# A change to a kernel

A Trainium2 kernel in raw Bass. Each change is traced through the code before it is run; then its result is given, and at the end why.

## The inputs

From the reference program:

~~~python
D_MODEL = 1024
BATCH = 1
SEQ = 512
DEPTH = 2
DEC_BATCH = 8
DEC_SEQ = 8
PAST_LEN = 1024
PAGE_SIZE = 128
N_A = DEPTH // 2
N_B = DEPTH - N_A
A_HEADS = 8
A_DK = 128
A_DV = 128
A_QK = A_HEADS * A_DK
A_VD = A_HEADS * A_DV
QKV_W = 2 * A_QK + A_VD
A_IN = QKV_W + A_VD + 2 * A_HEADS
A_CONV = 4
A_CHUNK = 64
B_HEADS = 8
B_DH = 64
B_VD = 2 * B_DH
B_QD = 2 * B_HEADS * B_DH
B_KVD = B_QD + B_HEADS * B_VD
ROPE_THETA = 10000.0
Q_BLOCK = 128
D_FF = 2816
F_CONV = 3
EPS = 1e-6
kernel_name = 'yoco_gdn_diffattn_convffn_step'
_drawn_inputs = setup_inputs
def setup_inputs(seed: int = 0) -> dict:
    key = jax.random.key(seed)
    ks = iter(jax.random.split(key, 40))
    f32 = jnp.float32
    def nrm(shape, scale):
        return jax.random.normal(next(ks), shape, f32) * scale
    def gain(shape):
        return 1.0 + nrm(shape, 0.02)
    n_pages = PAST_LEN // PAGE_SIZE
    n_used = DEC_BATCH * n_pages
    n_pool = n_used + max(n_used // 4, 1)
    page_table = jax.random.permutation(next(ks), n_pool)[:n_used].reshape(
        DEC_BATCH, n_pages).astype(jnp.int32)
    A = jax.random.uniform(next(ks), (N_A, A_HEADS), f32, 1.0, 16.0)
    dt = jnp.exp(jax.random.uniform(next(ks), (N_A, A_HEADS), f32, math.log(1e-3), math.log(1e-1)))
    return {
        'x_prompt': nrm((BATCH, SEQ, D_MODEL), 1.0),
        'x_sample': nrm((DEC_BATCH, DEC_SEQ, D_MODEL), 1.0),
        'state_delta': nrm((N_A, DEC_BATCH, A_HEADS, A_DK, A_DV), 0.1),
        'state_dconv': nrm((N_A, DEC_BATCH, A_CONV - 1, QKV_W), 1.0),
        'state_fconv': nrm((DEPTH, DEC_BATCH, F_CONV - 1, D_FF), 1.0),
        'cache_k': nrm((n_pool, PAGE_SIZE, 2 * B_HEADS, B_DH), 1.0),
        'cache_v': nrm((n_pool, PAGE_SIZE, B_HEADS, B_VD), 1.0),
        'page_table': page_table,
        'a_norm': gain((N_A, D_MODEL)),
        'a_w_in': nrm((N_A, D_MODEL, A_IN), D_MODEL ** -0.5),
        'a_conv_w': nrm((N_A, A_CONV, QKV_W), A_CONV ** -0.5),
        'a_A_log': jnp.log(A),
        'a_dt_bias': dt + jnp.log(-jnp.expm1(-dt)),
        'a_o_gain': gain((N_A, A_DV)),
        'a_w_out': nrm((N_A, A_VD, D_MODEL), A_VD ** -0.5),
        'kv_norm': gain((D_MODEL,)),
        'w_kv': nrm((D_MODEL, B_KVD), D_MODEL ** -0.5),
        'b_norm': gain((N_B, D_MODEL)),
        'b_w_q': nrm((N_B, D_MODEL, B_QD), D_MODEL ** -0.5),
        'b_lambda': nrm((N_B, 4, B_DH), 0.1),
        'b_subln': gain((N_B, B_VD)),
        'b_w_out': nrm((N_B, B_HEADS * B_VD, D_MODEL), (B_HEADS * B_VD) ** -0.5),
        'f_norm': gain((DEPTH, D_MODEL)),
        'f_w_up': nrm((DEPTH, D_MODEL, 2 * D_FF), D_MODEL ** -0.5),
        'f_conv_w': nrm((DEPTH, F_CONV, D_FF), F_CONV ** -0.5),
        'f_w_down': nrm((DEPTH, D_FF, D_MODEL), D_FF ** -0.5),
        'final_norm': gain((D_MODEL,)),
    }
def setup_inputs(seed=0):
    import zlib
    import numpy as np
    out = dict(_drawn_inputs(seed))
    spreads = {}
    factors = {'a_o_gain': 3.75, 'kv_norm': 2.85, 'b_norm': 5.566, 'b_subln': 6.295, 'final_norm': 2.79}
    for name, (base, spread) in spreads.items():
        noise = np.random.default_rng([zlib.crc32(name.encode()), seed]).standard_normal(out[name].shape)
        drawn = base * np.exp(spread * noise) if base else spread * noise
        out[name] = __import__('jax').numpy.asarray(drawn.astype(out[name].dtype))
    for name, factor in factors.items():
        out[name] = (out[name] * factor).astype(out[name].dtype)
    return out
~~~

## The kernel

This version passes the check below. Parts that the changes do not touch are left out, as marked.

~~~python
from contextlib import ExitStack
import concourse.bass as bass
from concourse import mybir
F32 = mybir.dt.float32
FR = mybir.dt.float32r
I32 = mybir.dt.int32
ALU = mybir.AluOpType
ACT = mybir.ActivationFunctionType
AX = mybir.AxisListType
P = 128
D = 1024
KB = D // P
SEQ = 512
NS = 8
TS = 8
ST = NS * TS
T = SEQ + ST
HALF = T // 2
TD = T + ST
NT = SEQ // P
H = 8
# ... lines 22 to 26 left out
FF = 2816
NF = FF // P
# ... lines 29 to 34 stand in the diff
SF = CF - 1 + TS
LA = SEQ + CA - 1 + NS * SA
LF = SEQ + CF - 1 + NS * SF
RA = NS * (CA - 1) + CA
RF = NS * (CF - 1) + CF
TA = (NS + 1) * (CA - 1)
# ... lines 41 to 47 stand in the diff
C_CAUSAL = 1424
C_NEW = 1552
# ... lines 50 to 52 left out
C_END = 2706
O_BASE = 16512
# ... lines 55 to 58 left out
O_C = O_RB + T
O_SM = O_C + 2720
O_S = O_SM + 1100
O_NT = O_S + H * P
O_W = O_NT + 2 * KB * TD
O_R = O_W + 12288
END = 53144
def yoco_step(nc, io):
# ... lines 67 to 73 left out
    with ctx:
        placed = {}
        def place(off, n, dtype):
            assert off + n <= END, (off, n)
            before = off % 8
            if (off, n, dtype) not in placed:
                placed[off, n, dtype] = nc.alloc_sbuf_tensor_at(
                    f"{'r' if dtype is FR else 'f'}{off}_{n}", [P, before + n], dtype,
                    offset=O_BASE + 4 * (off - before))
            return placed[off, n, dtype][:, before:before + n]
        pages = nc.alloc_sbuf_tensor_at("pages", [1, NS * NPG], I32, offset=O_BASE + 4 * END)
        PS = ctx.enter_context(nc.psum_tensor("PS", [P, 8, 512], F32))
        def sem(name):
            return ctx.enter_context(nc.semaphore(name))
# ... lines 88 to 98 left out
        def at(off, *shape):
            n = size(shape)
            return shaped(place(off, n, F32), shape)
        def at_r(off, *shape):
            n = size(shape)
            return shaped(place(off, n, FR), shape)
        def as_f(off, *shape):
            n = size(shape)
            return shaped(place(off, n, FR).bitcast(F32), shape)
# ... lines 108 to 112 left out
        C = at(O_C, C_END)
        ident, ones = C[:, C_ID:C_ID + P], C[:, C_ONE:C_ONE + P]
        S = at(O_S, H, P)
        sm = [O_SM]
        def small(*shape):
            v = at(sm[0], *shape)
            n = 1
            for s in shape:
                n *= s
            sm[0] += n
            assert sm[0] <= O_S
            return v
# ... lines 125 to 132 left out
        sp1, sp2, sp3 = small(NT + 1, H), small(NT + 1, H), small(NT + 1, H)
        betaS, gateS = small(4), small(4)
        rt = small(NT + 1)
        lamv = at(O_R + 14000, 4, 64)
        lamt = at(O_R + 14256, 2, 64)
        lams = small(2)
        lame = small(2)
        nlam = small(1)
        rowc = small(1)
        gx16 = small(4, 16)
# ... lines 143 to 150 stand in the diff
                self.n = n
                if raw is None:
                    raw = off
                else:
                    off -= n * w
                self.raw = [at(raw + i * w, KB, cols) for i in range(n)]
                self.raw2 = [at(raw + i * w, w) for i in range(n)]
                self.hi = [at_r(off + (n + 2 * i) * w, KB, cols) for i in range(n)]
                self.lo = [at_r(off + (n + 2 * i + 1) * w, KB, cols) for i in range(n)]
                self.hi2 = [at_r(off + (n + 2 * i) * w, w) for i in range(n)]
                self.lo2 = [at_r(off + (n + 2 * i + 1) * w, w) for i in range(n)]
                self.hi_f = [as_f(off + (n + 2 * i) * w, w) for i in range(n)]
# ... lines 163 to 168 left out
        X = at(oq, NT + 1, D)
# ... lines 170 to 189 left out
        o = O_R
        actH, actH_f, actL = at_r(o, 8, T), as_f(o, 8, T), at_r(o + 8 * T, 8, T); o += 16 * T
# ... lines 192 to 196 left out
        assert o <= O_R + 15862
        rowsF = at(O_R + 15862, FF)
# ... lines 199 to 227 stand in the diff
            "ld_c", "ld_x", "ld_g", "ld_ra", "ld_sm", "ld_ab", "ld_pt"))
        ld_in = [sem(f"ld_in{n}") for n in range(2)]
# ... lines 230 to 235 left out
        ld_kp = [sem(f"ld_kp{n}") for n in range(NPG)]
        ld_vp = [sem(f"ld_vp{n}") for n in range(NPG)]
        out_s, out_k = sem("out_s"), [sem("out_k0"), sem("out_k1")]
        out_rows = sem("out_rows")
# ... lines 240 to 266 left out
        s_gx, s_vexp, s_decay = sem("s_gx"), sem("s_vexp"), sem("s_decay")
        s_out = sem("s_out")
# ... lines 269 to 278 stand in the diff
        W_IN, W_WO, W_UP, W_KV = 0, [32, 120], [40, 128], 108
        X_A, X_Z, X_F, X_KV, X_O = 0, 8, [16, 40], 24, 32
        def one_of(i, n=1):
            return slice(i * n, (i + 1) * n) if isinstance(i, int) else bass.ds(i * n, n)
        def halves(bank):
            return PS[:, bank:bank + 2, 0:HALF]
        def two(v):
            return v.rearrange("p (a b) -> p a b", a=2)
        def bc(v, n):
            return v.unsqueeze(2).to_broadcast([v.shape[0], v.shape[1], n])
        def bu(v, n):
            return v.unsqueeze(1).to_broadcast([v.shape[0], n, v.shape[1]])
        def u4(v):
            return v.rearrange("p (u c) -> p u c", u=4)
        class Chain:
            def __init__(self, eng, s):
                self.eng, self.s, self.n, self.off = eng, s, 0, 0
            def link(self, ins):
                self.n += 1
                ins.then_inc(self.s, 1)
                self.eng.wait_ge(self.s, self.off + self.n)
            def enter(self, off):
                self.off, self.at = off, self.n
            def leave(self, per, count):
                assert self.n - self.at == per, (self.n - self.at, per)
                self.n, self.off = self.at + per * count, 0
# ... lines 305 to 310 left out
        def turns(groups):
            if len(groups) == 1:
                return [(r, groups[0]) for r in range(1, ROUNDS + 1)]
            first, second = groups
# ... lines 315 to 325 left out
        def _(sp):
# ... lines 327 to 380 left out
            def ffn(l):
# ... lines 382 to 413 left out
                sp.dma_start(p_fconv[l, 0], rowsF[0:CF - 1, :]).then_inc(out_rows, 16)
                sp.dma_start(s_fconv[l].rearrange("s r c -> (s r) c"), rowsF[CF - 1:TF, :]).then_inc(out_rows, 16)
# ... lines 416 to 418 left out
            def out_kv(n):
                c = n % 2
                for t in range(NT + 1):
                    rows = P if t < NT else ST
                    m = 5 * c + t
                    if n < 2:
                        sp.wait_ge(rope_done, m + 1)
                        src, s = tok[m % 2][0:rows, :], out_k[m % 2]
                        kd, sd = p_k, s_k
                    else:
                        sp.wait_ge(v_done, m + 1)
                        src, s = (Vp[:, t, c * 512:(c + 1) * 512] if t < NT else Vn[0:ST, c * 512:(c + 1) * 512]), out_s
                        kd, sd = p_v, s_v
                    dst = (kd[0].rearrange("t h d -> t (h d)")[t * P:(t + 1) * P, c * 512:(c + 1) * 512] if t < NT
                           else sd.rearrange("s t h d -> (s t) (h d)")[:, c * 512:(c + 1) * 512])
                    sp.dma_start(dst, src).then_inc(s, 16)
# ... lines 435 to 438 left out
                    out_kv((n - 3) // 2)
            sp.wait_ge(kv_mm, 30)
# ... lines 441 to 466 stand in the diff
                sp.wait_ge(yt_evac, t + 1)
                rows = P if t < NT else ST
                dst = y_prompt[0, t * P:(t + 1) * P, :] if t < NT else y_sample.rearrange("s t d -> (s t) d")
                sp.dma_start(dst, ytok[t % 2][0:rows, :]).then_inc(out_y[t % 2], 16)
            sp.wait_ge(out_y[0], 16 * 3)
            sp.wait_ge(out_y[1], 16 * 2)
            sp.wait_ge(out_rows, 16 * 6)
# ... lines 474 to 477 left out
        def _(pe):
            def mm(out, lhsT, rhs, start=True, stop=True):
                return nc.tensor.matmul(out, lhsT, rhs, start=start, stop=stop)
            def tr(out, in_, n=P):
                return nc.tensor.transpose(out, in_, ident[0:n, 0:n])
# ... lines 483 to 486 left out
            tr(PS[:, 0, 48:50], rowsH[0:2, 0:P], 2).then_inc(ct_done, 1)
# ... lines 488 to 492 left out
            for m in range(KB):
# ... lines 494 to 498 left out
                tr(PS[:, b + 1, 0:ST], X[0:ST, NT, m * P:(m + 1) * P], ST).then_inc(xt_done, 1)
# ... lines 500 to 591 left out
            def delta(groups, it, sample):
# ... lines 593 to 599 left out
                for r, g in turns(groups):
                    G = gA if g == 0 else gB
# ... lines 602 to 760 left out
            def kv_turn(r):
                rows = P if r % 5 < NT else ST
                pe.wait_ge(rope_done, r + 1)
                if r >= 2:
                    pe.wait_ge(kt_ev, r - 1)
# ... lines 766 to 789 left out
                            kv_turn({1: 4, 2: 9, 5: 14}[n])
# ... lines 791 to 900 stand in the diff
                    pe.wait_ge(hn_ln, H + m - 1)
# ... lines 902 to 905 left out
            channels3(4, woutB, W_WO[1], oh, ol, B_WO[1])
# ... lines 907 to 919 left out
        def _(dve):
            V = nc.vector
            ch = Chain(dve, dve_ch)
            link = ch.link
            def copy(out, in_):
                return V.tensor_copy(out, in_)
            def tt(out, a, b, op):
                return V.tensor_tensor(out, a, b, op)
# ... lines 928 to 1232 left out
            def rope(r, m, t, c):
# ... lines 1234 to 1251 left out
                tt(tok[r % 2][0:rows, :], ra[0:rows, :], rbb[0:rows, :], ALU.add).then_inc(rope_done, 1)
            for n in range(6):
                for q in (2 * n + 2, 2 * n + 3):
                    if q < 12:
                        gain_in(q)
                if n in (0, 1, 4, 5):
# ... lines 1258 to 1351 stand in the diff
                tt(ol[:, m, :], OT[:, m, :], oh_f[:, m, :], ALU.subtract).then_inc(xl_ready, 1)
            for m in range(H):
                dve.wait_ge(hn_rb, H + m + 1)
                V.scalar_tensor_tensor(OT[:, m, :], OT[:, m, :], hgT[:, 1:2], sqo[:, m, :], ALU.mult, ALU.mult
# ... lines 1356 to 1362 left out
            for t in range(NT + 1):
# ... lines 1364 to 1367 left out
                copy(two(ytok[t % 2][0:rows, :]), PS[0:rows, 2 + 2 * (t % 2):4 + 2 * (t % 2), :]).then_inc(yt_evac, 1)
        @block.scalar
        def _(act):
            A = nc.scalar
            ch = Chain(act, act_ch)
            link = ch.link
            def f(out, in_, func, **kw):
                return A.activation(out, in_, func, **kw)
            def copy(out, in_):
                return A.activation(out, in_, ACT.Copy)
# ... lines 1378 to 1442 left out
            def delta(groups, it, sample):
                for g in groups:
                    G = gA if g == 0 else gB
# ... lines 1446 to 1456 left out
                for r, g in turns(groups):
                    if r not in R_ACT:
                        continue
                    G = gA if g == 0 else gB
# ... lines 1461 to 1561 left out
            def turned(r):
                t, c = r % 5, (r // 5) % 2
                dst = KTp if r < 10 else QT
# ... lines 1565 to 1575 stand in the diff
                    act.wait_ge(ft_done, FT - 3 + 2 * n)
# ... lines 1577 to 1580 left out
            act.wait_ge(out_rows, 16 * 4)
            for n in range(6):
# ... lines 1583 to 1587 left out
                if n in (2, 3):
                    for t in range(NT + 1):
                        rows = P if t < NT else ST
                        act.wait_ge(kv_mm, 5 * n + t + 1)
                        c = slice((n - 2) * 512, (n - 1) * 512)
                        dst = Vp[:, t, c] if t < NT else Vn[0:ST, c]
                        A.activation(dst, PS[0:rows, t, :], ACT.Copy, scale=rt[0:rows, t:t + 1]).then_inc(v_done, 1)
# ... lines 1595 to 1597 left out
                if 2 * n + 3 < 12:
# ... lines 1599 to 1661 stand in the diff
                f(sqo[:, m, :], OT[:, m, :], ACT.Square).then_inc(hn_sq, 1)
            for m in range(H):
                act.wait_ge(hn_mm, H + m + 1)
                f(two(sqo[:, m, :]), halves(2 * (m % 2)), ACT.Ln, bias=eps, scale=1.0 / P).then_inc(hn_ln, 1)
            act.wait_ge(hn_ln, 2 * H)
            for m in range(H):
                f(sqo[:, m, :], sqo[:, m, :], ACT.Exp, scale=-0.5).then_inc(hn_rb, 1)
            for m in range(H):
                act.wait_ge(hn_out, H + m + 1)
                copy(oh[:, m, :], OT[:, m, :]).then_inc(xh_ready, 1)
# ... lines 1672 to 1675 left out
        def _(pool):
            G_ = nc.gpsimd
            ch = Chain(pool, pool_ch)
            link = ch.link
            def copy(out, in_):
                return G_.tensor_copy(out, in_)
            def mul(out, a, b):
                return G_.tensor_tensor(out, a, b, ALU.mult)
            def take_wait():
                link(mul(tick, eps, eps))
# ... lines 1686 to 1725 left out
            with pool.Fori(0, NQ // 2) as i:
                ch.enter(2 * i)
                for n in range(2):
# ... lines 1729 to 1732 left out
                    dst = tailA[:, bass.ds(2 * i + n, 1), :].rearrange("p a b -> p (a b)")
# ... lines 1734 to 1740 left out
            def delta(groups, it, sample):
                cp = C_SAMPLE if sample else C_PROMPT
                M = [C[:, cp + P * n:cp + P * (n + 1)] for n in range(4)]
                for g in groups:
                    G = gA if g == 0 else gB
# ... lines 1746 to 1751 left out
                    for s, hq in ((KS, H),):
# ... lines 1753 to 1755 left out
                        else:
                            src = qkvT[:, hq + 4 * g:hq + 4 * g + 4, bass.ds(it * P, P)]
                            dst = u4(G[:, s, :])
                        copy(dst, src).then_inc(stgP[g], 1)
                    mul(u4(G[:, GX, :]), bu(M[0], 4), bc(gt, P)).then_inc(stgP[g], 1)
                for r in R_POOL:
                    for g in groups:
                        G = gA if g == 0 else gB
# ... lines 1764 to 1811 left out
            def ffn(l):
# ... lines 1813 to 1815 left out
                def refill(i, n, t):
                    pool.wait_ge(w_hi, 4 * i + (W_UP[l] + t + n + 5))
                    G_.tensor_tensor(upW.lo2[n], upW.raw2[n], upW.hi_f[n], ALU.subtract).then_inc(w_lo, 1)
                for p in range(3):
                    with pool.Fori(0, NB[p] // 2) as i:
                        ch.enter(2 * i)
                        for n in range(2):
# ... lines 1823 to 1825 left out
                            take_wait()
                            dst = tailF[:, bass.ds(2 * i + (FB[p] + n), 1), :].rearrange("p a b -> p (a b)")
# ... lines 1828 to 1836 left out
                        ch.leave(2, NB[p] // 2)
# ... lines 1838 to 1841 left out
            for n in range(12):
                if n < 2:
                    pool.wait_ge(ft_done, FT - 2 + 2 * n)
# ... lines 1845 to 1878 stand in the diff
            ffn(1)
def constants():
# ... lines 1881 to 1924 left out
        args.append(nc.dram_tensor(name, a.shape, mybir.dt.from_np(a.dtype), kind="ExternalInput").ap())
# ... lines 1926 to 1928 left out
    for n, shape in enumerate(_OUTS):
# ... lines 1930 to 1933 left out
~~~

## The check

Each version is built for the chip and then run in the instruction-level simulator with its race detector on. The run must end, and the outputs must be finite and agree with the reference within bounds. A version can fail by a data race, a semaphore race, a deadlock, NaN or inf, wrong values, a read of memory that it has not written, or a refusal by the build. The simulator fills memory that was never written with NaN and refuses most reads of bytes that still belong to an earlier tile.

## Change 1, to the kernel above

~~~diff
--- before.py
+++ after.py
@@ -29,6 +29,7 @@
 PAST = 1024
 PAGE = 128
 NPG = PAST // PAGE
+KRING = 4
 EPS = 1e-6
 LAM_INIT = 0.8 - 0.6 * 0.7408182206817179
 SA = CA - 1 + TS
@@ -41,7 +42,7 @@
 TF = (NS + 1) * (CF - 1)
 FB, NB, FT = (0, 8, 16), (8, 8, 6), 2 * NF + 3 * KB
 TB = (0, 24, 48)
-DELTA_LINKS, DELTA_ACT, DELTA_POOL, PROMPT_LINKS = 28, 8, 8, 20
+DELTA_LINKS, DELTA_ACT, DELTA_POOL = 28, 8, 8
 C_ID, C_ONE, C_PROMPT, C_SAMPLE = 0, 128, 256, 768
 C_SAME = 1280
 C_SEQ16 = 1408
@@ -143,8 +144,8 @@
         egS = small(4, 16)
         taps = [small(RA) for _ in range(2)]
         gs = [[small(12), small(12), small(8), small(8), small(4), small(4), small(4)] for _ in range(2)]
-        mx, nmx, lsum, rl = small(4, 2), small(4, 2), small(4, 2), small(4, 2)
-        dmx, dnm, dl, drl = small(2), small(1), small(2), small(2)
+        nmx, lsum, rl, cmix = small(4, 2), small(4, 2), small(4, 2), small(4)
+        dnm, dl, drl = small(1), small(1), small(1)
         class Slots:
             def __init__(self, off, n, cols, raw=None):
                 w = KB * cols
@@ -199,29 +200,30 @@
         kvW = Slots(O_W, 2, 256)
         o = O_R
         KTp = at(o, H, SEQ); Vp = at(o + 4096, NT, D)
-        KT = at(o, H, PAST); woutB = Slots(o, 2, P); o += 8192
-        QT = at(o, H, T); oh, oh_f = at_r(o, H, T), as_f(o, H, T); o += H * T
-        OT = at(o, H, T); ol = at_r(o, H, T)
+        woutB = Slots(o, 2, P); o += 8192
+        QT = at(o, H, T); OT = at(o, H, T); ol = at_r(o, H, T)
+        o += H * T
+        oh, oh_f = at_r(o, H, T), as_f(o, H, T)
+        Kr = at(o, KRING, D)
+        QD, QD_all = at(o + KRING * D, 2, 144), at(o + KRING * D, 288)
+        sel = at(o + KRING * D + 288, ST)
         tok = [at(o, 512), at(o + 512, 512)]
         ra, rbb = at(o + 1024, 512), at(o + 1536, 512)
         cosr, sinr = at(o + 2048, NT + 1, 64), at(o + 2368, NT + 1, 64)
         o += H * T
         KTn = at(o, H, ST); o += H * ST
         Vn = at(o, D); o += D
-        Kr = at(O_NT + 4608, NPG, D)
-        Vr = at(O_NT + 12800, NPG, D)
         o = O_NT
-        QZ = at(o, NT, 2, P); o += 1024
+        KT = at(o, H, PAST); o += H * PAST
+        Vr = at(o, NPG, D); o += NPG * D
         Pm = [at(o + n * 1024, 2, 512) for n in range(2)]; o += 2048
         Am = [at(o + n * 512, 512) for n in range(2)]; o += 1024
+        dg = [at(o + n * P, P) for n in range(2)]; o += 256
+        Pd = at(o, PAST + ST); o += PAST + ST
+        PTd = at(o, NPG + 1, P); o += (NPG + 1) * P
+        Od = at(o, 2 * P); o += 256
+        assert o <= O_R
         ATm = [at(O_S + n * 512, 512) for n in range(2)]
-        om = [at(o + n * P, P) for n in range(2)]; o += 256
-        QD = at(O_NT, 2, 144)
-        QD_all = at(O_NT, 288)
-        Pd = at(O_NT + 1152, PAST + ST)
-        PTd = at(O_NT + 2304, NPG + 1, P)
-        sel = at(O_NT + 3456, ST)
-        Od = at(O_NT + 3584, 2 * P)
         sqo = at(O_NT + 4608, H, T)
         ytok = [at(O_R + n * D, D) for n in range(2)]
         ld_c, ld_x, ld_g, ld_ra, ld_sm, ld_ab, ld_pt = (sem(n) for n in (
@@ -269,10 +271,12 @@
         kv_mm, rope_read, rope_done, v_done, kt_tr, kt_ev = (sem(n) for n in (
             "kv_mm", "rope_read", "rope_done", "v_done", "kt_tr", "kt_ev"))
         lam_v, lam_e, lam_ok = sem("lam_v"), sem("lam_e"), sem("lam_ok")
-        pq, psc, pmx, pex, pam, pat, pae, ppv, pov, pot, poe = (sem(n) for n in (
-            "pq", "psc", "pmx", "pex", "pam", "pat", "pae", "ppv", "pov", "pot", "poe"))
-        k_tr, k_evD, k_evA, d_q, d_sc, d_mx, d_ex, d_pn, d_pt, d_pe, d_pv, d_o, d_ov, d_sel = (sem(n) for n in (
-            "k_tr", "k_evD", "k_evA", "d_q", "d_sc", "d_mx", "d_ex", "d_pn", "d_pt", "d_pe", "d_pv", "d_o", "d_ov", "d_sel"))
+        psc, pmx, pex, p_rl, pam, pdg, pat, pae, ppv, poe = (sem(n) for n in (
+            "psc", "pmx", "pex", "p_rl", "pam", "pdg", "pat", "pae", "ppv", "poe"))
+        k_tr, k_evD, k_evA, d_q, d_sc, d_mx, d_ex, d_pt, d_pe, d_pv, d_o, d_ov, d_sel = (sem(n) for n in (
+            "k_tr", "k_evD", "k_evA", "d_q", "d_sc", "d_mx", "d_ex", "d_pt", "d_pe", "d_pv", "d_o", "d_ov", "d_sel"))
+        K_BANK = (3, 7)
+        d_scores = PS.rearrange("p b n -> p (b n)")[:, 4 * 512:4 * 512 + PAST + ST]
         yt_done, yt_evac = sem("yt_done"), sem("yt_evac")
         B_IN, B_WO, B_DN = 0, [32, 48], [40, 56]
         M_WO = [32, 40]
@@ -441,26 +445,40 @@
             sp.wait_ge(kt_tr, 20)
             sp.wait_ge(out_k[0], 16 * 5)
             sp.wait_ge(out_k[1], 16 * 5)
+            sp.wait_ge(out_rows, 16 * 4)
             sp.wait_ge(ld_pt, 16)
-            def page(cache, ring, s, j, sems, n, free=None, count=None):
+            def page(cache, slot, landed, n, free=None, count=None):
                 idx = sp.value_load(pages[0:1, n], min_val=0, max_val=cache_k.shape[0] - 1)
                 if free is not None:
                     sp.wait_ge(free, count)
-                sp.dma_start(ring[:, j, :], cache[bass.ds(idx, 1)].rearrange("a p h d -> p (a h d)")
-                             ).then_inc(sems[j], 16)
+                sp.dma_start(slot, cache[bass.ds(idx, 1)].rearrange("a p h d -> p (a h d)")).then_inc(landed, 16)
+            def k_page(s, j, dyn):
+                page(cache_k, Kr[:, j % KRING], ld_kp[j], bass.ds(NPG * s + j, 1) if dyn else slice(NPG * s + j, NPG * s + j + 1),
+                     k_tr if dyn or s or j >= KRING else None, 2 * NPG * s + (2 * (j - KRING) + 2))
+            def v_page(s, j, dyn):
+                page(cache_v, Vr[:, j], ld_vp[j], bass.ds(NPG * s + j, 1) if dyn else slice(NPG * s + j, NPG * s + j + 1),
+                     d_pv if dyn or s else None, (NPG + 1) * s + (j + 1 - (NPG + 1)))
+            def pair_pages(p, more, dyn):
+                for j in range(KRING, NPG):
+                    k_page(p, j, dyn)
+                    if j % 2:
+                        for v in range(4):
+                            v_page(p, 2 * (j - 5) + v, dyn)
+                if more:
+                    for j in range(KRING):
+                        k_page(p + 1, j, dyn)
+            for j in range(KRING):
+                k_page(0, j, False)
+            for j in range(KRING, NPG):
+                k_page(0, j, False)
             for j in range(NPG):
-                page(cache_k, Kr, 0, j, ld_kp, slice(j, j + 1))
-            for j in range(NPG):
-                page(cache_v, Vr, 0, j, ld_vp, slice(j, j + 1))
-            def next_k(s, dyn):
-                for j in range(NPG):
-                    page(cache_k, Kr, s, j, ld_kp, bass.ds(NPG * s + j, 1) if dyn else slice(NPG * s + j, NPG * s + j + 1),
-                         k_tr, 2 * NPG * s + (2 * j + 2 - 2 * NPG))
-            next_k(1, False)
-            with sp.Fori(1, NS - 1) as s:
-                next_k(s + 1, True)
-            sp.wait_ge(k_tr, 2 * NPG * NS)
-            sp.wait_ge(d_sc, NS)
+                v_page(0, j, False)
+            for j in range(KRING):
+                k_page(1, j, False)
+            with sp.Fori(1, NS - 1) as p:
+                pair_pages(p, True, True)
+            pair_pages(NS - 1, False, False)
+            sp.wait_ge(ppv, 4 * H + 4)
             stream(b_w_out[0].rearrange("(k p) n -> p k n", p=P), woutB.raw, ld_wo, 4, w_lo, W_WO[1])
             ffn(1)
             for t in range(NT + 1):
@@ -791,110 +809,106 @@
             kv_turn(19)
             pe.wait_ge(kt_ev, 20)
             pe.wait_ge(v_done, 10)
-            def scores(p, qt):
-                if qt == 0:
-                    pe.wait_ge(pq, 2 * p + 3)
-                pe.wait_ge(pex, 4 * p + qt + 3)
+            def prompt_scores(p, qt):
+                n = (qt + 1) * P
+                pe.wait_ge(pex, 4 * p + (qt + 4))
                 for m in range(2):
-                    last = mm(PS[:, 2 * (qt % 2) + m, 0:(qt + 1) * P], QZ[:, qt, m, :],
-                              KTp[:, one_of(p), 0:(qt + 1) * P].rearrange("p a n -> p (a n)"))
+                    r = slice(64 * m, 64 * m + 64)
+                    mm(PS[:, m, 0:n], QT[r, one_of(p), qt * P:(qt + 1) * P].rearrange("p a n -> p (a n)"),
+                       KTp[r, one_of(p), 0:n].rearrange("p a n -> p (a n)"), True, False)
+                for m in range(2):
+                    last = mm(PS[:, m, n - P:n], ident, C[:, C_CAUSAL:C_CAUSAL + P], False, True)
                 last.then_inc(psc, 1)
             def turn_probs(p, qt):
-                pe.wait_ge(pam, 4 * p + qt + 5)
-                pe.wait_ge(pae, 4 * p + qt + 3)
+                pe.wait_ge(pam, 4 * p + (qt + 5))
+                pe.wait_ge(pdg, 4 * p + (qt + 1))
+                pe.wait_ge(pae, 4 * p + (qt + 4))
                 for kt in range(qt + 1):
-                    last = tr(PS[:, 4 + qt % 2, kt * P:(kt + 1) * P], Am[qt % 2][:, kt * P:(kt + 1) * P])
+                    last = mm(PS[:, 2, kt * P:(kt + 1) * P], Am[qt % 2][:, kt * P:(kt + 1) * P], dg[qt % 2])
                 last.then_inc(pat, 1)
             def values(p, qt):
-                pe.wait_ge(pae, 4 * p + qt + 5)
-                pe.wait_ge(poe, 4 * p + qt + 3)
+                pe.wait_ge(pae, 4 * p + (qt + 5))
+                pe.wait_ge(poe, 4 * p + (qt + 3))
                 for kt in range(qt + 1):
-                    last = mm(PS[:, 6 + qt % 2, 0:P], ATm[qt % 2][:, kt * P:(kt + 1) * P],
-                              Vp[:, kt, one_of(p, P)], kt == 0, kt == qt)
+                    last = mm(PS[:, 6, 256 + P * (qt % 2):384 + P * (qt % 2)], Vp[:, kt, one_of(p, P)],
+                              ATm[qt % 2][:, kt * P:(kt + 1) * P], kt == 0, kt == qt)
                 last.then_inc(ppv, 1)
-            def turn(p, qt):
-                pe.wait_ge(pov, 4 * p + qt + 1)
-                tr(PS[:, 6 + qt % 2, P:2 * P], om[qt % 2]).then_inc(pot, 1)
-            def head(p, more):
-                for qt in range(NT):
-                    turn_probs(p, qt)
-                    if qt:
-                        turn(p, qt - 1)
-                    if qt < 2:
-                        scores(p, qt + 2)
-                    elif more:
-                        scores(p + 1, qt - 2)
-                    values(p, qt)
-                turn(p, NT - 1)
-            scores(0, 0)
-            scores(0, 1)
-            with pe.Fori(0, H - 1) as p:
-                head(p, True)
-            head(H - 1, False)
-            pe.wait_ge(poe, 4 * H + 4)
-            def turn_pages(s, first):
-                for h in range(2 * NPG):
-                    j, n = h // 2, h // 2
+            def turn_pages(s, first, h0, n):
+                for h in range(h0, h0 + n):
+                    j = h // 2
                     if h % 2 == 0:
                         pe.wait_ge(ld_kp[j], 16 * s + 16)
-                    if not (first and n < 2):
-                        ev = k_evA if h % 2 == 0 else k_evD
-                        pe.wait_ge(ev, NPG * s + (n - 1))
+                    if not (first and h < 2):
+                        pe.wait_ge(k_evD if h % 2 else k_evA, NPG * s + j)
                     for c in range(4):
                         q = 4 * (h % 2) + c
-                        last = tr(PS[:, 3 + h % 4, c * P:(c + 1) * P], Kr[:, j, q * P:(q + 1) * P])
+                        last = tr(PS[:, K_BANK[h % 2], c * P:(c + 1) * P], Kr[:, j % KRING, q * P:(q + 1) * P])
                     last.then_inc(k_tr, 1)
-            def scores(s, between=None):
-                pe.wait_ge(d_q, s + 1)
-                pe.wait_ge(k_evA, NPG * s + NPG)
-                pe.wait_ge(k_evD, NPG * s + NPG)
-                for c in (2, 1, 0):
-                    if c == 0 and between is not None:
-                        between()
-                    n = 512 if c < 2 else ST
+            def d_scores_mm(s, parts):
+                for c in parts:
+                    if c == 2:
+                        pe.wait_ge(d_q, s + 1)
+                        pe.wait_ge(k_evA, NPG * s + NPG)
+                        pe.wait_ge(k_evD, NPG * s + NPG)
+                        mm(PS[:, 6, 0:ST], ident, C[:, C_NEW + ST * s:C_NEW + ST * (s + 1)], True, False)
                     for r in range(2):
                         for j in range(4):
                             q = 4 * r + j
                             rhs = KT[:, q, c * 512:(c + 1) * 512] if c < 2 else KTn[:, q, :]
-                            last = mm(PS[32 * j:32 * j + 32, c, 0:n], QD_all[:, 32 * q:32 * q + 32], rhs,
-                                      r == 0, r == 1)
-                last.then_inc(d_sc, 1)
-            def select(s):
-                pe.wait_ge(d_ov, s + 1)
-                for r in range(2):
-                    last = mm(PS[:, 7, 32 * r:32 * r + 32], Od[:, r * P:(r + 1) * P], sel[:, 32 * r:32 * r + 32])
-                last.then_inc(d_sel, 1)
-            def decode(s, more):
-                if more:
-                    turn_pages(s + 1, False)
-                pe.wait_ge(d_pn, s + 1)
-                pe.wait_ge(d_o, s + 1)
-                for j in range(NPG + 1):
-                    b = 7 if j < 4 else 2 if j < 8 else 1
-                    if j < NPG:
-                        last = tr(PS[:, b, (j % 4) * P:(j % 4 + 1) * P], Pd[:, j * P:(j + 1) * P])
-                    else:
-                        last = tr(PS[0:ST, b, 0:P], Pd[:, PAST:PAST + ST])
-                last.then_inc(d_pt, 1)
-                pe.wait_ge(d_pe, 2 * s + 2)
-                for j in range(NPG + 1):
+                            last = mm(PS[32 * j:32 * j + 32, 4 + c, 0:512 if c < 2 else ST],
+                                      QD_all[:, 32 * q:32 * q + 32], rhs, r == 0 and c < 2, r == 1)
+                    if c == 0:
+                        last.then_inc(d_sc, 1)
+            def d_turn_probs(s):
+                pe.wait_ge(d_ex, s + 1)
+                for j in range(NPG):
+                    tr(PS[:, 4 + j // 4, (j % 4) * P:(j % 4 + 1) * P], Pd[:, j * P:(j + 1) * P])
+                tr(PS[0:ST, 6, P:2 * P], Pd[:, PAST:PAST + ST]).then_inc(d_pt, 1)
+            def d_values(s, steps):
+                if 0 in steps:
+                    pe.wait_ge(d_pe, 2 * s + 2)
+                for j in steps:
                     k = P if j < NPG else ST
                     if j < NPG:
                         pe.wait_ge(ld_vp[j], 16 * s + 16)
                     v = (Vr[:, j, :] if j < NPG else Vn[0:ST, :]).rearrange("p (r g e) -> p r g e", r=2, g=4)
                     for g in range(4):
-                        last = mm(PS[32 * g:32 * g + 32, 0, 0:2 * P].rearrange("p (r e) -> p r e", r=2),
+                        last = mm(PS[32 * g:32 * g + 32, 4, 0:2 * P].rearrange("p (r e) -> p r e", r=2),
                                   PTd[0:k, j, 32 * g:32 * g + 32], v[:, :, g, :], j == 0, j == NPG)
                     last.then_inc(d_pv, 1)
-                if more:
-                    scores(s + 1, lambda: select(s))
-                else:
-                    select(s)
-            turn_pages(0, True)
-            scores(0)
-            with pe.Fori(0, NS - 1) as s:
-                decode(s, True)
-            decode(NS - 1, False)
+            def d_select(s):
+                pe.wait_ge(d_ov, s + 1)
+                pe.wait_ge(d_o, s + 1)
+                for r in range(2):
+                    last = mm(PS[:, 6, ST + 32 * r:ST + 32 * r + 32], Od[:, r * P:(r + 1) * P], sel[:, 32 * r:32 * r + 32])
+                last.then_inc(d_sel, 1)
+            def pair(p, s):
+                first = s is None
+                prompt_scores(p, 0)
+                turn_pages(p, first, 0, 4)
+                if not first:
+                    d_turn_probs(s)
+                for qt in range(1, NT):
+                    prompt_scores(p, qt)
+                    turn_pages(p, first, 4 * qt, 2)
+                    turn_probs(p, qt - 1)
+                    turn_pages(p, first, 4 * qt + 2, 2)
+                    values(p, qt - 1)
+                    if not first:
+                        if qt < 3:
+                            d_values(s, range(0, 4) if qt == 1 else range(4, NPG + 1))
+                        else:
+                            d_select(s)
+                d_scores_mm(p, (2, 1))
+                turn_probs(p, NT - 1)
+                d_scores_mm(p, (0,))
+                values(p, NT - 1)
+            pair(0, None)
+            for p in range(1, H):
+                pair(p, p - 1)
+            d_turn_probs(NS - 1)
+            d_values(NS - 1, range(NPG + 1))
+            d_select(NS - 1)
             for m in range(H):
                 pe.wait_ge(hn_sq, H + m + 1)
                 if m >= 2:
@@ -1258,94 +1272,78 @@
                     for t in range(NT + 1):
                         rope(5 * (n if n < 2 else n - 2) + t, 5 * n + t, t, n % 2)
             dve.wait_ge(out_rows, 16 * 4)
-            def soft(p, qt):
+            def p_max(p, qt):
+                dve.wait_ge(psc, 4 * p + (qt + 5))
+                V.tensor_reduce(nmx[:, qt, :], PS[:, 0:2, 0:(qt + 1) * P], AX.X, ALU.max, negate=True).then_inc(pmx, 1)
+            def p_mix(p, qt):
                 n = (qt + 1) * P
-                v = PS[:, 2 * (qt % 2):2 * (qt % 2) + 2, :]
-                dve.wait_ge(psc, 4 * p + qt + 5)
-                link(tt(v[:, :, n - P:n], v[:, :, n - P:n], bu(C[:, C_CAUSAL:C_CAUSAL + P], 2), ALU.add))
-                link(V.tensor_reduce(mx[:, qt, :], v[:, :, 0:n], AX.X, ALU.max))
-                V.tensor_scalar(nmx[:, qt, :], mx[:, qt, :], -0.125, None, ALU.mult).then_inc(pmx, 1)
-            def mix(p, qt):
-                n = (qt + 1) * P
-                dve.wait_ge(pex, 4 * p + qt + 5)
-                link(V.reciprocal(rl[:, qt, :], lsum[:, qt, :]))
-                link(tt(rl[:, qt, 1:2], rl[:, qt, 1:2], nlam, ALU.mult))
-                dve.wait_ge(pat, 4 * p + qt + 3)
-                link(V.tensor_scalar(Am[qt % 2][:, 0:n], Pm[qt % 2][:, 0, 0:n], rl[:, qt, 0:1], None, ALU.mult))
-                V.scalar_tensor_tensor(Am[qt % 2][:, 0:n], Pm[qt % 2][:, 1, 0:n], rl[:, qt, 1:2],
-                                       Am[qt % 2][:, 0:n], ALU.mult, ALU.add).then_inc(pam, 1)
-            def head_out(p, qt):
-                dve.wait_ge(ppv, 4 * p + qt + 5)
-                copy(om[qt % 2], PS[:, 6 + qt % 2, 0:P]).then_inc(pov, 1)
-            def head_turned(p, qt):
-                dve.wait_ge(pot, 4 * p + qt + 1)
+                dve.wait_ge(pex, 4 * p + (qt + 5))
+                V.reciprocal(rl[:, qt, :], lsum[:, qt, :]).then_inc(p_rl, 1)
+                dve.wait_ge(p_rl, 4 * p + (qt + 1))
+                link(V.scalar_tensor_tensor(cmix[:, qt:qt + 1], lsum[:, qt, 0:1], nlam, rl[:, qt, 1:2], ALU.mult,
+                                            ALU.mult))
+                dve.wait_ge(pat, 4 * p + (qt + 3))
+                V.scalar_tensor_tensor(Am[qt % 2][:, 0:n], Pm[qt % 2][:, 1, 0:n], cmix[:, qt:qt + 1],
+                                       Pm[qt % 2][:, 0, 0:n], ALU.mult, ALU.add).then_inc(pam, 1)
+            def p_out(p, qt):
+                dve.wait_ge(ppv, 4 * p + (qt + 5))
                 copy(OT[:, one_of(p), qt * P:(qt + 1) * P].rearrange("p a b -> p (a b)"),
-                     PS[:, 6 + qt % 2, P:2 * P]).then_inc(poe, 1)
-            def head(p, more):
-                for qt in range(NT):
-                    if qt < NT - 1:
-                        mix(p, qt + 1)
-                    elif more:
-                        mix(p + 1, 0)
-                    if qt:
-                        head_turned(p, qt - 1)
-                    if qt < 2:
-                        soft(p, qt + 2)
-                    elif more:
-                        soft(p + 1, qt - 2)
-                    head_out(p, qt)
-                head_turned(p, NT - 1)
-            soft(0, 0)
-            soft(0, 1)
-            mix(0, 0)
-            with dve.Fori(0, H - 1) as p:
-                ch.enter(PROMPT_LINKS * p)
-                head(p, True)
-                ch.leave(PROMPT_LINKS, H - 1)
-            head(H - 1, False)
-            def turned2(s, j):
+                     PS[:, 6, 256 + P * (qt % 2):384 + P * (qt % 2)]).then_inc(poe, 1)
+            def k_odd(s, j):
                 dve.wait_ge(k_tr, 2 * NPG * s + (2 * j + 2))
-                copy(KT[:, 4:8, j * PAGE:(j + 1) * PAGE],
-                     PS[:, 3 + (2 * j + 1) % 4, :].rearrange("p (q n) -> p q n", q=4)).then_inc(k_evD, 1)
-            def decode(s, more):
+                copy(KT[:, 4:8, j * PAGE:(j + 1) * PAGE], PS[:, K_BANK[1], :].rearrange("p (q n) -> p q n", q=4)
+                     ).then_inc(k_evD, 1)
+            def d_max(s):
                 dve.wait_ge(d_sc, s + 1)
-                link(tt(PS[:, 2, 0:ST], PS[:, 2, 0:ST],
-                        C[:, bass.ds(C_NEW + ST * s, ST)] if more else C[:, C_NEW + ST * s:C_NEW + ST * (s + 1)],
-                        ALU.add))
-                link(V.tensor_reduce(dmx[:, 0:1], PS[:, 0:2, :], AX.XY, ALU.max))
-                link(V.tensor_reduce(dmx[:, 1:2], PS[:, 2, 0:ST], AX.X, ALU.max))
-                link(tt(dmx[:, 0:1], dmx[:, 0:1], dmx[:, 1:2], ALU.max))
-                V.tensor_scalar(dnm, dmx[:, 0:1], -0.125, None, ALU.mult).then_inc(d_mx, 1)
-                if more:
-                    for j in range(3):
-                        turned2(s + 1, j)
+                V.tensor_reduce(dnm, d_scores, AX.X, ALU.max, negate=True).then_inc(d_mx, 1)
+            def d_rl(s):
                 dve.wait_ge(d_ex, s + 1)
-                link(tt(drl[:, 0:1], dl[:, 0:1], dl[:, 1:2], ALU.add))
-                link(V.reciprocal(drl[:, 0:1], drl[:, 0:1]))
-                link(tt(drl[:, 0:1], drl[:, 0:1], rowc, ALU.mult))
-                V.tensor_scalar(Pd, Pd, drl[:, 0:1], None, ALU.mult).then_inc(d_pn, 1)
-                if more:
-                    for j in range(3, NPG):
-                        turned2(s + 1, j)
+                link(V.reciprocal(drl, dl))
+                link(tt(drl, drl, rowc, ALU.mult))
+            def d_pe_copy(s):
                 dve.wait_ge(d_pt, s + 1)
-                copy(PTd[:, 0:4, :].rearrange("p a b -> p (a b)"), PS[:, 7, :]).then_inc(d_pe, 1)
+                copy(PTd[:, 0:4, :].rearrange("p a b -> p (a b)"), PS[:, 4, :]).then_inc(d_pe, 1)
+            def d_od(s):
                 dve.wait_ge(d_pv, (NPG + 1) * s + (NPG + 1))
-                copy(Od, PS[:, 0, 0:2 * P]).then_inc(d_ov, 1)
+                V.tensor_scalar(Od, PS[:, 4, 0:2 * P], drl, None, ALU.mult).then_inc(d_ov, 1)
+            def d_out(s):
                 dve.wait_ge(d_sel, s + 1)
-                dst = (OT[:, :, bass.ds(SEQ + TS * s, TS)] if more else OT[:, :, SEQ + TS * s:SEQ + TS * (s + 1)])
-                copy(dst, PS[:, 7, 0:ST].rearrange("p (q t) -> p q t", q=H)).then_inc(d_o, 1)
+                copy(OT[:, :, SEQ + TS * s:SEQ + TS * (s + 1)], PS[:, 6, ST:2 * ST].rearrange("p (q t) -> p q t", q=H)).then_inc(d_o, 1)
+            def pair(p, s):
+                first = s is None
+                if not first:
+                    d_max(s)
+                p_max(p, 0)
+                k_odd(p, 0)
+                k_odd(p, 1)
+                p_mix(p, 0)
+                for qt in range(1, NT):
+                    if not first and qt == 1:
+                        d_rl(s)
+                        d_pe_copy(s)
+                    if not first and qt == 3:
+                        d_od(s)
+                    p_max(p, qt)
+                    k_odd(p, 2 * qt)
+                    k_odd(p, 2 * qt + 1)
+                    p_mix(p, qt)
+                    p_out(p, qt - 1)
+                if not first:
+                    d_out(s)
+                p_out(p, NT - 1)
             dve.wait_ge(lam_ok, 1)
             rows = ident.rearrange("p (j r m t) -> p j r m t", j=4, r=2, m=2)
             for r in range(2):
                 link(tt(sel[:, 32 * r:32 * r + 32].rearrange("p (j t) -> p j t", j=4), rows[:, :, r, 0, :],
                         rows[:, :, r, 1, :], ALU.add))
-            for j in range(NPG):
-                turned2(0, j)
-            with dve.Fori(0, NS - 1) as s:
-                ch.enter(7 * s)
-                decode(s, True)
-                ch.leave(7, NS - 1)
-            decode(NS - 1, False)
+            pair(0, None)
+            for p in range(1, H):
+                pair(p, p - 1)
+            d_max(NS - 1)
+            d_rl(NS - 1)
+            d_pe_copy(NS - 1)
+            d_od(NS - 1)
+            d_out(NS - 1)
             dve.wait_ge(d_o, NS + 1)
             def o_low(m):
                 dve.wait_ge(xh_ready, X_O + m + 1)
@@ -1565,11 +1563,12 @@
                 act.wait_ge(kt_tr, r + 1)
                 src = PS[:, 5 + r % 2, :].rearrange("p (q n) -> p q n", q=4)
                 if t < NT:
-                    copy(dst[:, 4 * c:4 * c + 4, t * P:(t + 1) * P], src).then_inc(kt_ev, 1)
+                    f(dst[:, 4 * c:4 * c + 4, t * P:(t + 1) * P], src, ACT.Copy, scale=1.0 if r < 10 else 0.125
+                      ).then_inc(kt_ev, 1)
                 elif r < 10:
                     copy(KTn[:, 4 * c:4 * c + 4, :], src[:, :, 0:ST]).then_inc(kt_ev, 1)
                 else:
-                    copy(QT[:, 4 * c:4 * c + 4, SEQ:T], src[:, :, 0:ST]).then_inc(kt_ev, 1)
+                    f(QT[:, 4 * c:4 * c + 4, SEQ:T], src[:, :, 0:ST], ACT.Copy, scale=0.125).then_inc(kt_ev, 1)
             def half(n):
                 act.wait_ge(w_g, n + 1)
                 if n < 2:
@@ -1599,63 +1598,52 @@
                     act.wait_ge(kv_mm, 5 * n + 5)
                     half(2 * n + 3)
             turned(19)
-            def ex(p, qt):
+            def p_exp(p, qt):
                 n = (qt + 1) * P
-                act.wait_ge(pmx, 4 * p + qt + 1)
-                act.wait_ge(pam, 4 * p + qt + 3)
+                act.wait_ge(pmx, 4 * p + (qt + 1))
+                act.wait_ge(pam, 4 * p + (qt + 3))
                 for m in range(2):
-                    last = f(Pm[qt % 2][:, m, 0:n], PS[:, 2 * (qt % 2) + m, 0:n], ACT.Exp, bias=nmx[:, qt, m:m + 1],
-                             scale=0.125, accum_out=lsum[:, qt, m:m + 1])
+                    last = f(Pm[qt % 2][:, m, 0:n], PS[:, m, 0:n], ACT.Exp, bias=nmx[:, qt, m:m + 1],
+                             accum_out=lsum[:, qt, m:m + 1])
                 last.then_inc(pex, 1)
-            def at_(p, qt):
+            def p_turned(p, qt):
                 n = (qt + 1) * P
-                act.wait_ge(pat, 4 * p + qt + 5)
-                act.wait_ge(ppv, 4 * p + qt + 3)
-                copy(ATm[qt % 2][:, 0:n], PS[:, 4 + qt % 2, 0:n]).then_inc(pae, 1)
-            def head(p, more):
-                at_(p, 0)
-                ex(p, 2)
-                at_(p, 1)
-                ex(p, 3)
-                at_(p, 2)
-                if more:
-                    ex(p + 1, 0)
-                at_(p, 3)
-                if more:
-                    ex(p + 1, 1)
-            ex(0, 0)
-            ex(0, 1)
-            with act.Fori(0, H - 1) as p:
-                head(p, True)
-            head(H - 1, False)
-            def turned2(s, j):
+                act.wait_ge(pat, 4 * p + (qt + 5))
+                act.wait_ge(ppv, 4 * p + (qt + 3))
+                copy(ATm[qt % 2][:, 0:n], PS[:, 2, 0:n]).then_inc(pae, 1)
+            def k_even(s, j):
                 act.wait_ge(k_tr, 2 * NPG * s + (2 * j + 1))
-                copy(KT[:, 0:4, j * PAGE:(j + 1) * PAGE], PS[:, 3 + (2 * j) % 4, :].rearrange("p (q n) -> p q n", q=4)
+                copy(KT[:, 0:4, j * PAGE:(j + 1) * PAGE], PS[:, K_BANK[0], :].rearrange("p (q n) -> p q n", q=4)
                      ).then_inc(k_evA, 1)
-            act.wait_ge(ld_pt, 16)
-            def decode(s, more):
+            def d_exp(s):
                 act.wait_ge(d_mx, s + 1)
-                f(two(Pd[:, 0:PAST]), PS[:, 0:2, :], ACT.Exp, bias=dnm, scale=0.125, accum_out=dl[:, 0:1])
-                f(Pd[:, PAST:PAST + ST], PS[:, 2, 0:ST], ACT.Exp, bias=dnm, scale=0.125,
-                  accum_out=dl[:, 1:2]).then_inc(d_ex, 1)
-                if more:
-                    for j in range(NPG):
-                        turned2(s + 1, j)
+                f(Pd, d_scores, ACT.Exp, bias=dnm, accum_out=dl).then_inc(d_ex, 1)
+            def d_pe_copy(s):
                 act.wait_ge(d_pt, s + 1)
-                copy(PTd[:, 4:8, :].rearrange("p a b -> p (a b)"), PS[:, 2, :])
-                copy(PTd[0:ST, 8, :], PS[0:ST, 1, 0:P]).then_inc(d_pe, 1)
-                if more:
-                    for j in range(NPG):
-                        idx = act.value_load(pages[0:1, bass.ds(NPG * s + (NPG + j), 1)], min_val=0,
-                                             max_val=cache_v.shape[0] - 1)
-                        act.wait_ge(d_pv, (NPG + 1) * s + (j + 1))
-                        act.dma_start(Vr[:, j, :], cache_v[bass.ds(idx, 1)].rearrange("a p h d -> p (a h d)")
-                                      ).then_inc(ld_vp[j], 16)
-            for j in range(NPG):
-                turned2(0, j)
-            with act.Fori(0, NS - 1) as s:
-                decode(s, True)
-            decode(NS - 1, False)
+                copy(PTd[:, 4:8, :].rearrange("p a b -> p (a b)"), PS[:, 5, :])
+                copy(PTd[0:ST, 8, :], PS[0:ST, 6, P:2 * P]).then_inc(d_pe, 1)
+            def pair(p, s):
+                first = s is None
+                if not first:
+                    act.wait_ge(d_sc, s + 1)
+                k_even(p, 0)
+                if not first:
+                    d_exp(s)
+                p_exp(p, 0)
+                k_even(p, 1)
+                for qt in range(1, NT):
+                    if not first and qt == 1:
+                        d_pe_copy(s)
+                    k_even(p, 2 * qt)
+                    p_exp(p, qt)
+                    p_turned(p, qt - 1)
+                    k_even(p, 2 * qt + 1)
+                p_turned(p, NT - 1)
+            pair(0, None)
+            for p in range(1, H):
+                pair(p, p - 1)
+            d_exp(NS - 1)
+            d_pe_copy(NS - 1)
             first_out(1, woutB)
             act.wait_ge(d_o, NS + 1)
             for m in range(H):
@@ -1845,34 +1833,29 @@
                 low(kvW, n % 2, W_KV + n)
             pool.wait_ge(kv_mm, 30)
             pool.wait_ge(kt_ev, 20)
-            G_.memset(QZ.rearrange("p a b c -> p (a b c)"), 0.0).then_inc(pq, 1)
-            pool.wait_ge(pq, 1)
-            with pool.Fori(0, H) as p:
-                ch.enter(1 * p)
-                pool.wait_ge(psc, 4 * p + 4)
-                take_wait()
+            link(G_.memset(QD_all, 0.0))
+            def place(s):
                 for m in range(2):
                     r = slice(64 * m, 64 * m + 64)
-                    copy(QZ[r, :, m, :], QT[r, bass.ds(p, 1), 0:SEQ].rearrange("p a (t n) -> p (a t) n", n=P)
-                         ).then_inc(pq, 1)
-                ch.leave(1, H)
-            pool.wait_ge(poe, 4 * H + 4)
-            link(G_.memset(QD_all, 0.0))
-            def place(s, dyn):
-                for m in range(2):
-                    r = slice(64 * m, 64 * m + 64)
-                    src = QT[r, :, bass.ds(SEQ + TS * s, TS)] if dyn else QT[r, :, SEQ + TS * s:SEQ + TS * (s + 1)]
+                    src = QT[r, :, SEQ + TS * s:SEQ + TS * (s + 1)]
                     for v in range(2):
                         dst = QD[r, v, 0:P].rearrange("p (j x) -> p j x", j=4)[:, :, 8 * m:8 * m + 8]
                         ins = copy(dst, src[:, 4 * v:4 * v + 4, :])
                 ins.then_inc(d_q, 1)
-            place(0, False)
-            with pool.Fori(1, NS) as s:
-                ch.enter(s + (-1))
-                pool.wait_ge(d_sc, s)
+                pool.wait_ge(d_q, s + 1)
+            def scales(p):
+                for qt in range(NT):
+                    pool.wait_ge(p_rl, 4 * p + (qt + 1))
+                    pool.wait_ge(pat, 4 * p + (qt + 3))
+                    take_wait()
+                    G_.tensor_scalar(dg[qt % 2], ident, rl[:, qt, 0:1], None, ALU.mult).then_inc(pdg, 1)
+            place(0)
+            scales(0)
+            for p in range(1, H):
+                pool.wait_ge(d_sc, p)
                 take_wait()
-                place(s, True)
-                ch.leave(1, NS - 1)
+                place(p)
+                scales(p)
             for n in range(2):
                 low(woutB, n, W_WO[1] + n)
             out_product(1, woutB)
~~~

### Trace

1. Hunks in order.
- `KRING = 4` is added; `PROMPT_LINKS` goes.
- Small tiles: `mx`, `dmx` go; `cmix` is new; `dl`, `drl` shrink to one column.
- Layout: `QT`, `OT`, `ol` now share one range. `Kr` (4 slots), `QD`, `sel` alias `oh`, and `Kr` also `tok`. `KT` moves to `O_NT`, and `Vr`, `Pm`, `Am`, `dg`, `Pd`, `PTd`, `Od` now follow it there.
- Semaphores: `p_rl`, `pdg` are new; `pq`, `pov`, `pot`, `d_pn` go. `K_BANK = (3, 7)`; `d_scores` spans banks 4, 5 and bank 6 columns 0:8.
- SP: a ring of four K pages; V pages move from ACT to SP; the tail waits on `ppv`.
- PE, DVE, ACT: prompt head p and sample s = p-1 interleave in `pair`. Banks 0, 1 hold prompt scores, 2 turned probabilities, 3 and 7 K pages, 4 and 5 decode data, and bank 6 four separate ranges.
- ACT `turned`: Q is scaled by 0.125.
- Pool: the `QZ` loop goes; `scales` writes `dg`.

2. Space. From `O_NT`: 8192 + 8192 + 2048 + 1024 + 256 + 1032 + 1152 + 256 = 22152 words. `O_R - O_NT` = 2·8·640 + 12288 = 22528, so `assert o <= O_R` holds with 376 words spare. `Kr`+`QD`+`sel` = 4096 + 288 + 64 = 4448, inside the 4608 words of `oh`.

3. SP page indices. In `pair_pages`, j=5 gives V pages 0..3 and j=7 gives `2 * (7 - 5) + v` = 4..7. `k_page(0, 4)` waits `k_tr >= 2`, the two transposes of slot 0. `k_page(1, 0)` waits 16 - 8 + 2 = 10, which covers h=8, 9 of sample 0, page 4, slot 0. `v_page(1, 0)` waits `d_pv >= 1`; PE raises that in pair 1 at qt=1, after pages 0..3 of sample 1, which SP issued earlier. Does SP block K pages that PE needs? SP order for p=1 is k4, k5, v0..3, k6, k7, v4..7. v3 needs `d_pv >= 4`, reached before PE asks for k4 at qt=2. v7 needs `d_pv >= 8`, reached at the end of qt=2 with only k4, k5. No cycle there.

4. Seeds. The counts such as `pex >= 4p + qt + 4` assume the same offset of 4 as the old `+3`/`+5` forms, and `d_ov`/`d_o` a seed for `d_o`; the seeding lines are left out. The new `p_rl` and `pdg` are unseeded and are waited with `+1`, which agrees.

5. Banks 0, 1. `prompt_scores(p, qt)` waits `pex >= 4p+qt+4`, the exp of the previous tile; that exp followed `pmx`, so both readers are done. `p_max` waits `psc`, `p_exp` waits `pmx`; DVE and ACT read in turn. The group is `True, False` then a mask matmul `False, True` on columns n-P:n, whose bits were just set, so the mask adds. The two scores use different row tiles (partitions 0 and 64) but write banks 0 and 1.

6. Bank 6 users. PE writes 0:64 (`d_scores_mm`, c=2), 64:128 (`d_select`), 128:256 (`d_turn_probs`) and 256:512 (`values`). DVE reads 256:512 (`p_out`), 0:64 (`d_max`), 64:128 (`d_out`); ACT reads 0:64 (`d_exp`) and 128:256 (`d_pe_copy`). In the passing code `om` traffic alternated banks 6 and 7. The Trainium skill, PSUM — Partial Sum Buffer, states that two engines on one bank and quadrant at once collide even on disjoint columns, and that guarding goes by bank, not by address.

7. Pair 0, PE after qt=1: `values(0, 0)` writes bank 6, 256:384, raising `ppv` to 5. DVE order is `p_max(0,1)`, `k_odd(0,2)`, `k_odd(0,3)`, `p_mix(0,1)`, `p_out(0,0)`, `p_max(0,2)`. Can `values(0, 1)` overlap `p_out(0, 0)`? Its own wait is `poe >= 4`, the seed alone. But before it PE runs `turn_pages(0, first, 10, 2)`; h=11 waits `k_evD >= 5`, which is `k_odd(0, 4)`, issued on DVE after `p_out(0, 0)`. The PSUM page gives the DVE queue as strict FIFO, so this pair is spaced in practice. `values(0, 2)` is covered likewise by h=15 waiting `k_evD >= 7`.

8. End of pair 0. PE order: `values(0, 2)` raises `ppv` to 7, then `d_scores_mm(0, (2, 1))`. Its waits are `d_q >= 1`, `k_evA >= 8`, `k_evD >= 8`. DVE at qt=3 runs `p_max(0,3)`, `k_odd(0,6)`, `k_odd(0,7)`, `p_mix(0,3)`, `p_out(0,2)`. `k_evD` reaches 8 at `k_odd(0,7)`, before `p_out(0,2)`. So `mm(PS[:, 6, 0:ST], ident, ...)` and eight more matmuls into `PS[32j:32j+32, 6, 0:ST]` start with no wait on `poe`. `p_out(0,2)` waits only `ppv >= 7` and reads `PS[:, 6, 256:384]` on all 128 partitions. Does another line order the two? PE's next DVE-fed wait is `pam` in `turn_probs(0, 3)`, after the c=2 matmuls, and `pam` comes from `p_mix`, ahead of `p_out`. DVE does not wait on `d_sc` until the next pair. The PE write and the DVE read of bank 6 are unordered in both directions.

9. Next on PE, `values(0, 3)` writes bank 6, 384:512, after `poe >= 6`, which is only `p_out(0, 1)`. `p_out(0, 2)` raises `poe` to 7 and is not awaited. `d_sc` rises before `values(0,3)` completes, yet `d_max(0)` sits behind `p_out(0,3)` on DVE, so that read is covered. `values(0,3)` against `p_out(0,2)` stays open.

10. Pair p ≥ 1 adds more. After `d_select(s)` raises `d_sel`, DVE's `d_out(s)` reads bank 6, 64:128, while PE goes straight to `d_scores_mm(p, (2, 1))` writing bank 6, 0:64; its waits were met before `d_out`. At qt=1 both `d_pe_copy` wait `d_pt`: DVE reads bank 4, ACT banks 5 and 6. `values(p, 0)` waits `pae`, issued on ACT after that copy.

11. `KT` reuse. `k_even(p, 0)` follows `act.wait_ge(d_sc, s + 1)` and `k_odd(p, 0)` follows `d_max(s)`, so sample p-1's score matmuls are finished before `KT` is overwritten.

12. `QT`/`OT` alias. `p_out(p, qt)` overwrites the Q tile that `prompt_scores(p, qt)` read; the chain `psc`→`pmx`→`pex`→`pam`→`pat`→`pae`→`ppv` orders it. `d_out(s)` overwrites what `place(s)` read, behind `d_q`→`d_sc`→`d_sel`.

13. Values. `Am = Pm1·cmix + Pm0` with `cmix = l0·nlam/l1`, and the matmul with `dg = ident·rl0` transposes and divides by l0. `drl` moves onto `Od`, whose partitions are the query rows. `scales` waits `p_rl` before reading `rl`, and `pat` before reusing `dg`. `accum_out=dl` spans three banks in one instruction, 1032 columns, under the 4K PSUM free-size limit.

14. Weighing. Space, ring counts and arithmetic hold on the printed lines; a deadlock was not found, with seeds unseen. The first open fault is step 8: bank 6 written by PE and read by DVE with no semaphore either way, on every schedule, repeated in steps 9 and 10. The columns are disjoint, so a pass remains possible if timing keeps them apart and only bytes are compared. The forecast is a PSUM bank conflict reported as a data race.

Verdict before the run: it fails with a data race (chance of passing: 33 in 100).

### Result

The version failed with a data race.

~~~text
PsumBankConflict: PSUM bank conflict (core 0): DVE READ(PS) and the earlier PE WRITE(PS) both use PSUM bank 6, partitions 0-31, and nothing orders them: the earlier instruction is PE instruction #8151 and engine DVE is only synchronized with PE instructions through #8150.
Prior Instruction I-5968 :  PE Matmult wait:S[k_evD]>=8 out=[dt.float32@PS_set+3072:[[4096, 128], [1, 64]]] in=[dt.float32@f6336_2706_57_set+1552:[[2706, 128], [1, 64]], dt.float32@f6336_2706_57_set:[[2706, 128], [1, 128]]] start_tensor_calc=True stop_tensor_calc=False tile_size=(128, 128) tile_position=(0, 0) 
Current Instruction I-10727 : DVE TensorCopy wait:S[ppv]>=7 out=[dt.float32@f41900_4608_176_set+260:[[4612, 128], [1, 128]]] in=[dt.float32@PS_set+3328:[[4096, 128], [1, 128]]]  update:S[poe]++1
Prior Instruction Traceback:
  File
~~~

## Trying a fix

Step 8 found it: PE #8151 is the mask matmul of `d_scores_mm(0, (2, 1))`, the `ppv` >= 7 TensorCopy is `p_out(0, 2)`. Bank 6 needs waits on `poe` and `d_o`. Steps 9 and 10 need them too, as does `d_select(s)` against `p_out(p, 2)`.

~~~diff
--- before.py
+++ after.py
@@ -829,5 +829,5 @@
             def values(p, qt):
                 pe.wait_ge(pae, 4 * p + (qt + 5))
-                pe.wait_ge(poe, 4 * p + (qt + 3))
+                pe.wait_ge(poe, 4 * p + (qt + 4))
                 for kt in range(qt + 1):
                     last = mm(PS[:, 6, 256 + P * (qt % 2):384 + P * (qt % 2)], Vp[:, kt, one_of(p, P)],
@@ -848,4 +848,6 @@
                 for c in parts:
                     if c == 2:
+                        pe.wait_ge(poe, 4 * s + 7)
+                        pe.wait_ge(d_o, s + 1)
                         pe.wait_ge(d_q, s + 1)
                         pe.wait_ge(k_evA, NPG * s + NPG)
@@ -899,4 +901,5 @@
                             d_values(s, range(0, 4) if qt == 1 else range(4, NPG + 1))
                         else:
+                            pe.wait_ge(poe, 4 * p + 7)
                             d_select(s)
                 d_scores_mm(p, (2, 1))
~~~

Each PE write to bank 6 now follows the last DVE read of it: `poe` counts `p_out` and `d_o` counts `d_out`. Every copy awaited needs only PE work issued earlier, so no cycle appears. The counts rest on likely seeds of 4 for `poe` and 1 for `d_o`, which the old final waits `4 * H + 4` and `NS + 1` support. The main risk is a later fault that the first one hid, in the aliased ranges or the left-out lines. Chance of passing: 68 in 100.

The patched version passed the check.

The pass confirms the seeds that the forecast called likely. `NS + 1` is not only an old wait: `dve.wait_ge(d_o, NS + 1)` still stands. The patch cures the fault, though not run on a chip. It gives up the bank 5 matmuls running beside `p_out` and `d_out`. `qt + 4` in `values` repeats order that other waits already give; no run tested a hunk alone.

## Why change 1 failed

The deciding rule is from the Trainium skill, PSUM — Partial Sum Buffer: two engines on one bank and quadrant need ordering, even on disjoint columns. On a chip an overlap raises `PSUM_COLLISION` and mostly corrupts the read; whether they overlap depends on timing (not run).

Before the change, `pe.wait_ge(poe, 4 * H + 4)` separated prompt from decode; the change dropped it.

The trace in hindsight. Step 8 decided it. Three steps miscounted `PAST + ST`, which is 1024 + 64 = 1088:
- Step 1, "bank 6 columns 0:8": the range is 0:64.
- Step 2, "1032", "22152 words", "376 words spare": 1088, 22208 and 320; the assert still holds.
- Step 13, "1032 columns": 1088, still under 4K.

Step 14's doubt, "only bytes are compared", is settled: the check also refuses disjoint columns of one bank. Step 4 rested on left-out seeding lines, and steps 7 to 9 used those seeds. The further conflicts of steps 9 and 10 were not reported in the failing run; the patched version orders both. Step 10 also left out `d_select(s)` writing bank 6 while `p_out(p, 2)` may read it, which the patched version orders through `poe`.

To carry over. When two formerly separate phases are interleaved and share a PSUM bank at disjoint columns, list every PE, DVE and ACT access to that bank. For any two accesses by different engines in the same quadrant, reads included, find a semaphore chain that orders them. Check especially what a removed phase-boundary wait used to order.
